# A change to a kernel

A Trainium2 kernel in raw Bass for eight cores. Each change is traced through the code before it is run; then its result is given, and at the end why.

## The reference

~~~python
import math
import jax, jax.numpy as jnp
from jax import lax
import numpy as np
D_MODEL = 1024
BATCH = 4
SEQ = 8192
DEPTH = 1
HEAD_DIM = 64
HEADS_PER_GROUP = 4
DILATED_PATTERNS = ((128, 1), (512, 4), (2048, 16))
N_GROUPS_A = 3
N_HEADS_A = N_GROUPS_A * HEADS_PER_GROUP
ATTN_WIDTH = N_HEADS_A * HEAD_DIM
ATTN_OUT_WIDTH = HEADS_PER_GROUP * HEAD_DIM
ALIBI_SPAN = 8.0
MASK_VALUE = -1e30
CONV_WIDTH = 768
CONV_K = 3
N_BRANCHES = 2
IN_COLS = 3 * ATTN_WIDTH + 3 * CONV_WIDTH + N_BRANCHES * D_MODEL
N_EXPERT_GROUPS = 4
EXPERTS_PER_GROUP = 8
N_EXPERTS = N_EXPERT_GROUPS * EXPERTS_PER_GROUP
TOP_K_WITHIN = 2
EXPERT_FF = 512
RMS_EPS = 1e-6
kernel_name = "hybrid_dilated_attn_shortconv_hmoe_encoder"
def rmsnorm(x, g):
    xf = x.astype(jnp.float32)
    y = xf * lax.rsqrt(jnp.mean(xf * xf, axis=-1, keepdims=True) + RMS_EPS) * g.astype(jnp.float32)
    return y.astype(x.dtype)
def alibi_slopes(n):
    return np.array([2.0 ** (-ALIBI_SPAN * (i + 1) / n) for i in range(n)], dtype=np.float32)
def dilated_window_attention(q, k, v, window, dilation, slopes):
    B, S, H, E = q.shape
    half = window // (2 * dilation)
    blk = half
    L = S // dilation
    nblk = -(-L // blk)
    Lp = nblk * blk
    def strided(a):
        return a.reshape(B, L, dilation, H, E).transpose(0, 2, 1, 3, 4)
    qs = jnp.pad(strided(q), ((0, 0), (0, 0), (0, Lp - L), (0, 0), (0, 0)))
    qs = qs.reshape(B, dilation, nblk, blk, H, E)
    def neighbours(a):
        ap = jnp.pad(strided(a), ((0, 0), (0, 0), (blk, Lp - L + blk), (0, 0), (0, 0)))
        return jnp.concatenate(
            [ap[:, :, s * blk:s * blk + Lp].reshape(B, dilation, nblk, blk, H, E) for s in range(3)],
            axis=3)
    ks = neighbours(k)
    vs = neighbours(v)
    scores = jnp.einsum('bdnqhe,bdnkhe->bdnhqk', qs, ks).astype(jnp.float32) * (E ** -0.5)
    qi = jnp.arange(blk)[:, None]
    kc = jnp.arange(3 * blk)[None, :]
    delta = kc - blk - qi
    key_pos = jnp.arange(nblk)[:, None, None] * blk - blk + kc[None]
    valid = (jnp.abs(delta) <= half)[None] & (key_pos >= 0) & (key_pos < L)
    dist = (jnp.abs(delta) * dilation).astype(jnp.float32)
    scores = scores - slopes.astype(jnp.float32)[:, None, None] * dist
    scores = jnp.where(valid[:, None], scores, MASK_VALUE)
    m = jnp.max(scores, axis=-1, keepdims=True)
    p = jnp.exp(scores - m)
    denom = jnp.sum(p, axis=-1, keepdims=True)
    out = jnp.einsum('bdnhqk,bdnkhe->bdnqhe', p, vs.astype(jnp.float32))
    out = out / jnp.moveaxis(denom, 3, 4)
    lse = jnp.moveaxis((m + jnp.log(denom))[..., 0], 3, 4)
    out = out.reshape(B, dilation, Lp, H, E)[:, :, :L].transpose(0, 2, 1, 3, 4).reshape(B, S, H, E)
    lse = lse.reshape(B, dilation, Lp, H)[:, :, :L].transpose(0, 2, 1, 3).reshape(B, S, H)
    return out, lse
def dilated_attention_mixer(q, k, v):
    B, S, _ = q.shape
    shp = (B, S, N_GROUPS_A, HEADS_PER_GROUP, HEAD_DIM)
    q, k, v = q.reshape(shp), k.reshape(shp), v.reshape(shp)
    slopes = jnp.asarray(alibi_slopes(N_HEADS_A).reshape(N_GROUPS_A, HEADS_PER_GROUP))
    outs, lses = [], []
    for g, (window, dilation) in enumerate(DILATED_PATTERNS):
        o, l = dilated_window_attention(q[:, :, g], k[:, :, g], v[:, :, g], window, dilation, slopes[g])
        outs.append(o)
        lses.append(l)
    outs = jnp.stack(outs, axis=0)
    w = jax.nn.softmax(jnp.stack(lses, axis=0), axis=0)
    merged = jnp.sum(w[..., None] * outs, axis=0)
    return merged.reshape(B, S, ATTN_OUT_WIDTH).astype(q.dtype)
def short_conv_mixer(b_gate, c_gate, x_in, conv_w):
    u = c_gate * x_in
    kern = conv_w.astype(u.dtype)[:, None, :]
    conv = lax.conv_general_dilated(u, kern, window_strides=(1,), padding=((CONV_K // 2, CONV_K // 2),),
                                    dimension_numbers=('NWC', 'WIO', 'NWC'), feature_group_count=CONV_WIDTH)
    return b_gate * conv
def hierarchical_moe(h, w_route_group, b_route_group, w_route_expert, b_route_expert, w1, w3, w2):
    B, S, D = h.shape
    t = h.reshape(B * S, D)
    coarse = (t @ w_route_group).astype(jnp.float32) + b_route_group.astype(jnp.float32)
    fine = (t @ w_route_expert).astype(jnp.float32) + b_route_expert.astype(jnp.float32)
    fine = fine.reshape(-1, N_EXPERT_GROUPS, EXPERTS_PER_GROUP)
    p_group = jax.nn.softmax(coarse, axis=-1)
    g_idx = lax.top_k(coarse, 1)[1][:, 0]
    pg = jnp.take_along_axis(p_group, g_idx[:, None], axis=1)[:, 0]
    fine_sel = jnp.take_along_axis(fine, g_idx[:, None, None], axis=1)[:, 0]
    p_exp = jax.nn.softmax(fine_sel, axis=-1)
    top_vals, top_idx = lax.top_k(p_exp, TOP_K_WITHIN)
    gate_w = pg[:, None] * top_vals / jnp.sum(top_vals, axis=-1, keepdims=True)
    expert_id = g_idx[:, None] * EXPERTS_PER_GROUP + top_idx
    combine = jnp.sum(jax.nn.one_hot(expert_id, N_EXPERTS, dtype=jnp.float32) * gate_w[..., None], axis=1)
    combine = combine.astype(t.dtype)
    out = jnp.zeros_like(t)
    for e in range(N_EXPERTS):
        hid = jax.nn.silu(t @ w1[e]) * (t @ w3[e])
        out = out + combine[:, e:e + 1] * (hid @ w2[e])
    return out.reshape(B, S, D)
def setup_inputs(seed: int = 0) -> dict:
    key = jax.random.key(seed)
    ks = jax.random.split(key, 20)
    f32 = jnp.float32
    D = D_MODEL
    def nrm(k, shape, fan_in):
        return jax.random.normal(k, shape, f32) * (fan_in ** -0.5)
    return {
        "x": jax.random.normal(ks[0], (BATCH, SEQ, D), f32),
        "norm_mix_g": 1.0 + 0.02 * jax.random.normal(ks[1], (DEPTH, D), f32),
        "w_in": nrm(ks[2], (DEPTH, D, IN_COLS), D),
        "b_gate": 0.01 * jax.random.normal(ks[3], (DEPTH, N_BRANCHES * D), f32),
        "conv_w": nrm(ks[4], (DEPTH, CONV_K, CONV_WIDTH), CONV_K),
        "w_attn_out": nrm(ks[5], (DEPTH, ATTN_OUT_WIDTH, D), ATTN_OUT_WIDTH),
        "w_conv_out": nrm(ks[6], (DEPTH, CONV_WIDTH, D), CONV_WIDTH),
        "w_out": nrm(ks[7], (DEPTH, D, D), D),
        "norm_ffn_g": 1.0 + 0.02 * jax.random.normal(ks[8], (DEPTH, D), f32),
        "w_route_group": nrm(ks[9], (DEPTH, D, N_EXPERT_GROUPS), D),
        "b_route_group": 0.01 * jax.random.normal(ks[10], (DEPTH, N_EXPERT_GROUPS), f32),
        "w_route_expert": nrm(ks[11], (DEPTH, D, N_EXPERTS), D),
        "b_route_expert": 0.01 * jax.random.normal(ks[12], (DEPTH, N_EXPERTS), f32),
        "w1": nrm(ks[13], (DEPTH, N_EXPERTS, D, EXPERT_FF), D),
        "w3": nrm(ks[14], (DEPTH, N_EXPERTS, D, EXPERT_FF), D),
        "w2": nrm(ks[15], (DEPTH, N_EXPERTS, EXPERT_FF, D), EXPERT_FF),
        "norm_final_g": 1.0 + 0.02 * jax.random.normal(ks[16], (D,), f32),
    }
def reference(x, norm_mix_g, w_in, b_gate, conv_w, w_attn_out, w_conv_out, w_out, norm_ffn_g,
              w_route_group, b_route_group, w_route_expert, b_route_expert, w1, w3, w2, norm_final_g):
    B, S, D = x.shape
    split_at = [ATTN_WIDTH, 2 * ATTN_WIDTH, 3 * ATTN_WIDTH,
                3 * ATTN_WIDTH + CONV_WIDTH, 3 * ATTN_WIDTH + 2 * CONV_WIDTH, 3 * ATTN_WIDTH + 3 * CONV_WIDTH]
    for l in range(DEPTH):
        h = rmsnorm(x, norm_mix_g[l])
        proj = h @ w_in[l]
        q, k, v, bg, cg, xin, gate_logits = jnp.split(proj, split_at, axis=-1)
        y_a = dilated_attention_mixer(q, k, v) @ w_attn_out[l]
        y_b = short_conv_mixer(bg, cg, xin, conv_w[l]) @ w_conv_out[l]
        gates = jax.nn.sigmoid(gate_logits + b_gate[l]).reshape(B, S, N_BRANCHES, D)
        merged = gates[:, :, 0] * y_a + gates[:, :, 1] * y_b
        x = x + merged @ w_out[l]
        h2 = rmsnorm(x, norm_ffn_g[l])
        x = x + hierarchical_moe(h2, w_route_group[l], b_route_group[l], w_route_expert[l],
                                 b_route_expert[l], w1[l], w3[l], w2[l])
    return rmsnorm(x, norm_final_g)
~~~

## The kernel

This version passes the check below. Parts that the changes do not touch are left out, as marked.

~~~python
import numpy as np
from contextlib import ExitStack
import concourse.bass as bass
import concourse.mybir as mybir
from concourse.bass_utils import run_bass_kernel_spmd
F32 = mybir.dt.float32
BF16 = mybir.dt.bfloat16
I32 = mybir.dt.int32
AF = mybir.ActivationFunctionType
ALU = mybir.AluOpType
AX = mybir.AxisListType
D = 1024
U = 2048
HALO = 1024
EXT = U + 2 * HALO
NT_EXT = EXT // 128
NT_OWN = U // 128
DIL = (1, 4, 16)
NVT = (17, 20, 32)
VT_OFF = (0, 17, 37)
NVT_ALL = 69
NE = 32
FF = 512
IN_COLS = 6656
N_CORES = 8
SEQ = 8192
MASKV = -30000.0
NTOK = 2 * U
# ... lines 29 to 37 stand in the diff
    return r * (NVT[g] // DIL[g]) + kt
ENG = {"pe": "PE", "sp": "SP"}
class Late:
    def __init__(self, fn):
# ... lines 42 to 48 left out
class Buf:
    __slots__ = ("name", "w", "r", "sem", "cnt", "bar")
    def __init__(self, name, bar=True):
        self.name = name
        self.bar = bar
        self.w = None
        self.r = {}
        self.sem = None
        self.cnt = 0
class Sched:
    CE = ("pe", "act", "dve", "pool")
    ALL = ("pe", "act", "dve", "pool", "sp")
    def __init__(self, nc, es):
# ... lines 62 to 64 left out
        self.esem = {e: es.enter_context(nc.semaphore("es_" + e)) for e in self.CE}
# ... lines 66 to 72 left out
    def _wait(self, eng, ev):
        if ev is None:
            return
        sem, val = ev
        if eng == "pe" and sem is self.esem["pe"]:
            return
        key = id(sem)
# ... lines 80 to 82 left out
        self.prog[eng].append(("w", None, sem, val))
# ... lines 84 to 90 left out
    def _commit(self, ev, reads, writes):
        sem, val = ev
        for b in reads:
            b.r[id(sem)] = ev
# ... lines 95 to 97 left out
    def op(self, eng, fns, reads=(), writes=()):
        self._deps(eng, reads, writes)
        if not isinstance(fns, (list, tuple)):
            fns = [fns]
        calls = [f(REC) for f in fns]
        for c in calls[:-1]:
            self.prog[eng].append(("i", c, None, 0))
        self.ecnt[eng] += 1
        sem = self.esem[eng]
        self.prog[eng].append(("i", calls[-1], sem, 1))
        ev = (sem, self.ecnt[eng])
        self._commit(ev, reads, writes)
        self.ninstr += len(fns)
        return ev
    def dma(self, q, fn, reads=(), writes=(), sembuf=None):
        self._deps(q, reads, writes)
        b = sembuf
        if b.sem is None:
            if b.name in self.semcache:
                old = self.semcache[b.name]
                b.sem, b.cnt = old.sem, old.cnt
                self.dma_bufs.remove(old)
            else:
                b.sem = self.es.enter_context(self.nc.semaphore("ds%d" % self.nsem))
                self.nsem += 1
            self.semcache[b.name] = b
            self.dma_bufs.append(b)
        b.cnt += 16
        self.prog[q].append(("i", fn(REC), b.sem, 16))
        ev = (b.sem, b.cnt)
        self._commit(ev, reads, writes)
        return ev
    def replay(self, eng, e):
        for kind, c, sem, inc in self.prog[eng]:
            if kind == "w":
                e.wait_ge(sem, inc)
            elif kind == "f":
                c(e)
            else:
# ... lines 137 to 149 left out
                if sem is not None:
                    ins.then_inc(sem, inc)
# ... lines 152 to 156 left out
    def run(self, eng, fn, reads=()):
        self._deps(eng, reads, ())
        self.prog[eng].append(("f", fn, None, 0))
    def barrier(self):
        for e in self.ALL:
            for x in self.CE:
                if self.ecnt[x] > 0:
                    self._wait(e, (self.esem[x], self.ecnt[x]))
        for b in self.dma_bufs:
            if b.bar:
                for e in self.ALL:
                    self._wait(e, (b.sem, b.cnt))
def build_nc(NU):
    nc = bass.Bass("TRN2", target_bir_lowering=False)
    es_outer = ExitStack()
    with es_outer as es:
        S = Sched(nc, es)
        def din(name, shape):
            return nc.dram_tensor(name, list(shape), F32, kind="ExternalInput").ap()
        x_d = din("x", [NU, EXT, D])
        kb_d = din("kbias", [128, NU * NVT_ALL])
# ... lines 178 to 180 left out
        g1_d = din("norm_mix_g", [128, 8])
        bg_d = din("b_gate", [128, 16])
        cw_d = din("conv_w", [128, 18])
# ... lines 184 to 186 left out
        g2_d = din("norm_ffn_g", [128, 8])
        wrg_d = din("w_route_group", [D, 4])
        brg_d = din("b_route_group", [4])
        wre_d = din("w_route_expert", [D, NE])
        bre_d = din("b_route_expert", [NE])
        wexp_d = din("w_experts", [NE, 128, WROW])
# ... lines 193 to 199 stand in the diff
        x1_d = nc.dram_tensor("x1_rows", [NTOK, D], F32).ap()
        y_d = nc.dram_tensor("y_rows", [NSLOT_T * 128, D], F32).ap()
        out_d = nc.dram_tensor("out", [NU * U, D], F32, kind="ExternalOutput").ap()
        def sb(name, shape, dt):
# ... lines 204 to 210 stand in the diff
        cwcol = sb("cwcol", [128, 6, 3], F32)
        br_bc = sb("br_bc", [128, 36], F32)
        kbias = sb("kbias_sb", [128, NU * NVT_ALL], F32)
        stat_a = sb("stat_a", [128, 64], F32)
        stat_b = sb("stat_b", [128, 64], F32)
        stat_c = sb("stat_c", [128, 64], F32)
        wr_bf = sb("wr_bf", [128, 8, 36], BF16)
        mhalf = sb("mhalf", [128, 1], F32)
        b_const = Buf("const")
        b_constp = Buf("constp")
# ... lines 221 to 225 left out
        def view(off, shape, dt):
            n = 1
            for s_ in shape[1:]:
                n *= s_
            esz = 2 if dt == BF16 else 4
            nb = n * esz
            assert off % 4 == 0 and nb % 4 == 0 and off + nb <= ARENA, (off, nb)
            ap = arena[:, off // 4:(off + nb) // 4]
            if dt != F32:
                ap = ap.bitcast(dt)
            if len(shape) == 3:
                ap = ap.rearrange("p (a b) -> p a b", a=shape[1])
            elif len(shape) == 4:
                ap = ap.rearrange("p (a b c) -> p a b c", a=shape[1], b=shape[2])
            return ap
        KB = 1024
        banks = [es.enter_context(nc.psum_tensor("bank%d" % i, [128, 512], F32)) for i in range(8)]
# ... lines 243 to 260 stand in the diff
            S.op("act", lambda e: e.activation(out=sq_ap, in_=src_ap, func=AF.Square, accum_out=ca),
                 reads=src_bufs, writes=[sq_buf, st])
        def norm_rstd(si):
            st = b_stat[si % 64]
            ca = stat_a[:, si % 64:si % 64 + 1]
            cb = stat_b[:, si % 64:si % 64 + 1]
# ... lines 267 to 273 stand in the diff
            cc = stat_c[:, si % 64:si % 64 + 1]
            S.op("act", lambda e: e.activation(out=xn_ap, in_=src_ap, func=AF.Identity, scale=cc),
                 reads=src_bufs + [st], writes=[xn_buf])
            pt = bank_bf(pbank)
            S.op("pe", [lambda e, c=c: e.transpose(out=pt[:, c, :], in_=xn_ap[:, c * 128:(c + 1) * 128], identity=ident_bf[:, :])
                        for c in range(8)], reads=[xn_buf, b_constp], writes=[pb[pbank]])
# ... lines 280 to 282 left out
        pc = [0]
        def precast(n):
            if pc[0] >= 3 * NE:
                return
            S._wait("pool", (S.esem["pe"], S.ecnt["pe"]))
            while n > 0 and pc[0] < 3 * NE:
                ex, j = divmod(pc[0], 3)
                pc[0] += 1
                n -= 1
                js = slice(j * 4096, (j + 1) * 4096)
                S.dma("pool", lambda e, ex=ex, js=js: e.dma_start(out=wb_d[ex][:, js], in_=wexp_d[ex][:, js]), sembuf=b_wb)
            b_wb.w = (b_wb.sem, b_wb.cnt)
# ... lines 295 to 301 stand in the diff
            xts = [view(64 * KB + i * 4 * KB, [128, D], F32) for i in range(NXS)]
            b_xt = [Buf("xt%d" % i) for i in range(NXS)]
            xns = [view(96 * KB + i * 2 * KB, [128, D], BF16) for i in range(2)]
            b_xn = [Buf("xn%d" % i) for i in range(2)]
            sq = view(100 * KB, [128, D], BF16)
            b_sq = Buf("sq")
            def p1_dma(t):
                S.dma("sp", lambda e: e.dma_start(out=xts[t % NXS], in_=x_d[u, t * 128:(t + 1) * 128, :]),
# ... lines 310 to 315 stand in the diff
            b_wqkv = [Buf("wqkv_%d" % j) for j in range(3)]
            ab_sb = view(A3 + 12 * KB, [128, 6, 512], F32)
            b_ab = Buf("abias")
            def load_qkv(g):
                for j in range(3):
                    S.dma("pool", lambda e, j=j, g=g: e.dma_start(out=wqkv[:, j, :, :].rearrange("p c n -> p (c n)"), in_=wqkv_d[g][j]),
                          writes=[b_wqkv[j]], sembuf=b_wqkv[j])
# ... lines 323 to 326 left out
            for t in range(NT_EXT):
# ... lines 328 to 334 left out
                if t == NT_EXT - NXS:
                    S.dma("sp", lambda e: e.dma_start(out=ab_sb, in_=abias_d.rearrange("p (a b) -> p a b", a=6)), writes=[b_ab], sembuf=b_ab)
            S.barrier()
            q_sb = view(A1, [128, 2, 2, U], BF16)
            k_sb = view(A1 + 16 * KB, [128, 2, EXT], BF16)
            v_sb = view(A1 + 32 * KB, [128, 32, 256], BF16)
            b_q, b_k, b_v = Buf("q"), Buf("k"), Buf("v")
            S.op("dve", [lambda e: e.memset(q_sb[64:128, :, 0, :], 0.0), lambda e: e.memset(q_sb[0:64, :, 1, :], 0.0)], writes=[b_q])
            acc_od = view(128 * KB, [128, 4, U], F32)
            b_acc_od = Buf("acc_od")
            NSL = 4
            pTs = [view(A3 + i * KB, [128, 512], BF16) for i in range(NSL)]
            Ssb = [view(A3 + 4 * KB + i * 2 * KB, [128, 512], F32) for i in range(NSL)]
            b_pT = [Buf("pT%d" % i) for i in range(NSL)]
# ... lines 349 to 351 left out
            def load_wcv(c):
                S.dma("pool", lambda e: e.dma_start(out=wcv[c % 2].rearrange("p j c n -> p (j c n)"), in_=wcv_d[c]),
                      writes=[b_wcv[c % 2]], sembuf=b_wcv[c % 2])
            pbi = 0
            evac_i = 0
# ... lines 357 to 364 stand in the diff
                    if evac_i % 2 == 0:
                        S.op("act", lambda e: e.copy(out=dst, in_=src), reads=reads, writes=writes)
                    else:
                        S.op("dve", lambda e: e.tensor_copy(out=dst, in_=src), reads=reads, writes=writes)
                for c in range(2):
                    for tb in range(4):
                        bk = pbi % 4
                        pbi += 1
                        t0 = HALO + tb * 512
                        S.op("pe", [lambda e, dc=dc, bk=bk, c=c, t0=t0: e.matmul(banks[bk][:, :], lhsT=wqkv[:, 0, dc, c * 128:(c + 1) * 128],
                                                                              rhs=hT[:, dc, t0:t0 + 512], start=(dc == 0), stop=(dc == 7))
                                    for dc in range(8)], reads=[bw[0], b_hT[t0 // 512]], writes=[pb[bk]])
                        S.op("act", lambda e: e.copy(out=q_sb[0:64, c, 0, tb * 512:(tb + 1) * 512], in_=banks[bk][0:64, :]), reads=[pb[bk]], writes=[b_q])
                        S.op("dve", lambda e: e.tensor_copy(out=q_sb[64:128, c, 1, tb * 512:(tb + 1) * 512], in_=banks[bk][64:128, :]), reads=[pb[bk]], writes=[b_q])
                precast(1)
# ... lines 380 to 398 stand in the diff
                    pair = vlist[i0:i0 + 2]
                    fns = []
                    for pi, (r, kt) in enumerate(pair):
                        s0 = HALO + r + dil * (128 * kt - 64)
                        for dc in range(8):
                            fns.append(lambda e, dc=dc, bk=bk, pi=pi, s0=s0: e.matmul(
# ... lines 405 to 416 left out
                def emit_S(i):
                    r, j, kk = steps[i]
                    kt = j + kk
                    bk = 2 + (i % NSL)
                    ks = HALO + r + dil * (128 * kt - 64) - kbase
                    qs = r + dil * 128 * j
                    fns = []
# ... lines 424 to 428 left out
                    sl = i % NSL
# ... lines 430 to 435 left out
                def emit_rest(i):
                    r, j, kk = steps[i]
                    kt = j + kk
                    sl = i % NSL
                    vl = vt_local(g, r, kt)
                    nb = 6 + ((i // 2) % 2)
                    fns = []
# ... lines 443 to 458 stand in the diff
                        src = banks[nb][:, :].rearrange("p (a b) -> p a b", a=4)
                        if g == 0:
                            S.op("dve", lambda e: e.tensor_copy(out=dst, in_=src), reads=[pb[nb]], writes=[b_acc_od])
                        else:
                            S.op("dve", lambda e: e.tensor_tensor(out=dst, in0=dst, in1=src, op=ALU.add), reads=[pb[nb]], writes=[b_acc_od])
                emit_S(0)
                emit_S(1)
                emit_S(2)
                for i in range(len(steps)):
# ... lines 468 to 474 stand in the diff
            ybT = view(A1, [128, 6, U], BF16)
# ... lines 476 to 493 stand in the diff
            c1_sb = [view(A1 + 24 * KB + i * 2 * KB, [128, 512], F32) for i in range(2)]
            u_sb = [view(A1 + 28 * KB + i * 9 * KB, [128, UW], F32) for i in range(2)]
            b_cg = [Buf("cg%d" % i) for i in range(2)]
# ... lines 497 to 510 stand in the diff
                      writes=[b_bun[sl][2]], sembuf=b_bun[sl][2])
                S.dma("pool", lambda e: e.dma_start(out=wg_b[sl].rearrange("p a c n -> p (a c n)"), in_=wgt_d[dcol]),
                      writes=[b_bun[sl][0]], sembuf=b_bun[sl][0])
            def conv_in(c, tb, it):
# ... lines 515 to 518 left out
                t0 = HALO + tb * 512
# ... lines 520 to 552 left out
            def load_xin(ot):
                S.dma("sp", lambda e: e.dma_start(out=acc[ot % 6], in_=x_d[u, HALO + ot * 128:HALO + (ot + 1) * 128, :]),
                      writes=[b_xin[ot % 6]], sembuf=b_xin[ot % 6])
            load_wcv(1)
            S.dma("pool", lambda e: e.dma_start(out=wout_sb.rearrange("p c n -> p (c n)"), in_=wout_d), writes=[b_wout], sembuf=b_wout)
            its = [(c, tb) for c in range(6) for tb in range(4)]
# ... lines 559 to 572 stand in the diff
            def mcol(tok):
                return tok if tok < 1024 else 3072 + (tok - 1024)
            b_mrg = [Buf("mrg%d" % i) for i in range(4)]
            gts = [view(A1 + 24 * KB + i * 2 * KB, [128, 512], F32) for i in range(4)]
            b_gt = [Buf("gt%d" % i) for i in range(4)]
# ... lines 578 to 589 stand in the diff
                    mc = mcol(tb * 512)
                    ps = 4 * (it4 % 2)
                    gs = 2 * (it4 % 2)
                    it4 += 1
                    bYA, bYB, bG0, bG1 = ps, ps + 1, ps + 2, ps + 3
                    S.op("pe", [lambda e, h=h: e.matmul(banks[bYA][:, :], lhsT=wao_b[sl][:, h, :], rhs=attn_T[:, h, blk],
# ... lines 596 to 617 left out
            S.barrier()
# ... lines 619 to 624 left out
            def p4_wout(ot):
                mc = mcol(ot * 128)
                for half in range(2):
                    bk = (ot % 2) * 2 + half
                    hs = slice(half * 512, (half + 1) * 512)
# ... lines 630 to 634 left out
            def p4_rest(ot):
# ... lines 636 to 638 left out
                S.dma("sp", lambda e: e.dma_start(out=xn_d[r0:r0 + 128, :], in_=xns4[i]), reads=[b_xn4[i]], sembuf=b_xn4[i])
                S.dma("sp", lambda e: e.dma_start(out=x1_d[r0:r0 + 128, :], in_=acc[ot % 6]), reads=[b_xin[ot % 6]], sembuf=b_xin[ot % 6])
            def p4_router(ot):
                bk = 6 + (ot % 2)
# ... lines 643 to 652 left out
            for ot in range(NT_OWN):
                if ot + 3 < NT_OWN:
                    p4_wout(ot + 3)
                if ot + 2 < NT_OWN:
                    norm_sq(acc[(ot + 2) % 6], [b_xin[(ot + 2) % 6]], sq4, b_sq4, ot + 2)
                    norm_rstd(ot + 2)
                p4_rest(ot)
                if ot >= 1:
# ... lines 661 to 670 stand in the diff
        tok_i = view(KEEP + 512, [128, NTK], I32)
        tab_i = view(KEEP + 1024, [128, 4], I32)
        b_slot, b_tok, b_tab, b_gate = Buf("slot"), Buf("tok"), Buf("tab"), Buf("gate")
        off = [0]
        def rv(shape, dt=F32):
            n = 1
            for s_ in shape[1:]:
                n *= s_
            nb = (n * (2 if dt == BF16 else 4) + 63) // 64 * 64
            v = view(off[0], shape, dt)
            off[0] += nb
            return v
        rc = rv([128, RC])
        b_rc = Buf("rc")
        S.dma("sp", lambda e: e.dma_start(out=rc, in_=rc_d[:, :]), writes=[b_rc], sembuf=b_rc)
# ... lines 686 to 695 left out
        def dv(fn, rd=(), wr=None):
            S.op("dve", fn, reads=[b_rc] + list(rd), writes=[b_r] if wr is None else [b_r] + list(wr))
# ... lines 698 to 737 left out
        tokp = rv([128, NTK])
        tokf = rv([128, NTK])
        ge = rv([128, NE])
# ... lines 741 to 747 stand in the diff
        LG = [b_log]
        def bc(ap, n):
            return ap.unsqueeze(2).to_broadcast([128, T, n])
        def first_hot(val, mx, n, cw, scr, dst):
# ... lines 752 to 805 left out
        dv(lambda e: e.tensor_scalar(out=ge, in0=ends, scalar1=pcol, scalar2=None, op0=ALU.is_le))
        dv(lambda e: e.tensor_scalar(out=gm1, in0=ends, scalar1=1.0, scalar2=pcol, op0=ALU.add, op1=ALU.is_le))
        dv(lambda e: e.tensor_reduce(out=ek[:, 0:1], in_=ge, axis=AX.X, op=ALU.add))
        dv(lambda e: e.tensor_reduce(out=ek[:, 1:2], in_=gm1, axis=AX.X, op=ALU.add))
        dv(lambda e: e.tensor_tensor(out=gm1, in0=ge, in1=nem, op=ALU.mult))
# ... lines 811 to 819 stand in the diff
            dv(lambda e, hf=hf: e.tensor_tensor(out=Sv[:, hf * 16:(hf + 1) * 16, :], in0=banks[hf][:, :].rearrange("p (t e) -> p t e", e=NE),
                                                in1=offs.unsqueeze(1).to_broadcast([128, 16, NE]), op=ALU.add), [pb[hf]])
        for kk, Ex in ((0, E1), (1, E2)):
            dv(lambda e, Ex=Ex: e.tensor_tensor(out=SE, in0=Sv, in1=Ex, op=ALU.mult))
            dv(lambda e, kk=kk: e.tensor_reduce(out=slot_f[:, kk, :], in_=SE, axis=AX.X, op=ALU.add))
# ... lines 825 to 831 left out
        for kk, (Bx, Ax) in ((0, (Boh, Aoh)), (1, (Boh2, Aoh2))):
# ... lines 833 to 855 left out
        S.barrier()
# ... lines 857 to 872 left out
        NYS = 4
# ... lines 874 to 877 left out
        def ring_load(j):
            def go(e):
                regs["ld"] = (S.reg(e, "ld_e", tab_i[j:j + 1, 0:1], NE - 1), S.reg(e, "ld_s", tab_i[j:j + 1, 2:3], (RING - 1) * WB, 1024),
                              S.reg(e, "ld_c", tab_i[j:j + 1, 3:4], 1) if j > 0 else None)
            S.run("sp", go, reads=[b_tab])
            S.dma("sp", lambda e: e.dma_start(out=Late(lambda: ring_at(regs["ld"][1], 0, WROW)),
                                              in_=Late(lambda: wb_d[bass.ds(regs["ld"][0], 1)].rearrange("a p n -> p (a n)")),
                                              cond=Late(lambda: regs["ld"][2])),
                  reads=[b_wb], writes=[b_ring[j % RING]], sembuf=b_ring[j % RING])
        def gather(j):
            S.dma("pool", lambda e: e.indirect_dma_start(out=xg[j % NXG], out_offset=None, in_=xn_d,
                                                         in_offset=bass.IndirectOffsetOnAxis(ap=tok_i[:, j:j + 1], axis=0)),
                  reads=[b_tok], writes=[b_xg[j % NXG]], sembuf=b_xg[j % NXG])
# ... lines 891 to 916 left out
        def m_down(j):
            for hf in range(2):
                bk = 4 + 2 * (j % 2) + hf
                S.op("pe", [lambda e, fc=fc, hf=hf, bk=bk: e.matmul(banks[bk][:, :], lhsT=hT2[j % 2][:, fc, :],
                                                                    rhs=Late(lambda: ring_at(regs["pe%d" % (j % 2)], 8192 + fc * 1024 + hf * 512, 512)),
                                                                    start=(fc == 0), stop=(fc == 3)) for fc in range(4)],
                     reads=[b_hT2[j % 2], b_ring[j % RING]], writes=[pb[bk]])
                dst = ys[j % NYS][:, hf * 512:(hf + 1) * 512]
                if hf == 0:
                    S.op("act", lambda e, bk=bk, dst=dst: e.copy(out=dst, in_=banks[bk][:, :]), reads=[pb[bk]], writes=[b_ys[j % NYS]])
                else:
# ... lines 928 to 936 stand in the diff
                gather(j + 3)
            if j < NJ:
                m_A(j)
            if j >= 1:
                m_hT(j - 1)
            if j < NJ:
                m_B(j)
            if j + 1 < NJ:
# ... lines 945 to 952 stand in the diff
        S.dma("sp", lambda e: e.dma_start(out=gF, in_=gf_d.partition_broadcast(128)), writes=[b_gF], sembuf=b_gF)
        NC_ = 6
        yas = [view(4 * KB + i * 4 * KB, [128, D], F32) for i in range(NC_)]
# ... lines 956 to 964 left out
        def c_load(t):
            i = t % NC_
            S.dma("sp", lambda e: e.dma_start(out=xrs[i], in_=x1_d[t * 128:(t + 1) * 128, :]), writes=[b_xr[i]], sembuf=b_xr[i])
            S.dma("pool", lambda e: e.indirect_dma_start(out=yas[i], out_offset=None, in_=y_d,
                                                         in_offset=bass.IndirectOffsetOnAxis(ap=slot_i[:, 0, t:t + 1], axis=0)),
                  reads=[b_slot], writes=[b_ya[i]], sembuf=b_ya[i])
            S.dma("pool", lambda e: e.indirect_dma_start(out=ybs[i], out_offset=None, in_=y_d,
                                                         in_offset=bass.IndirectOffsetOnAxis(ap=slot_i[:, 1, t:t + 1], axis=0)),
                  reads=[b_slot], writes=[b_yb2[i]], sembuf=b_yb2[i])
# ... lines 974 to 984 left out
        for t in range(T):
            if t + 1 < T:
                c_add(t + 1)
            sl = t % 4
            cc = stat_c[:, t:t + 1]
            S.op("dve", lambda e, t=t, sl=sl, cc=cc: e.scalar_tensor_tensor(out=ost[sl], in0=xrs[t % NC_], scalar=cc, in1=gF, op0=ALU.mult, op1=ALU.mult),
                 reads=[b_xr[t % NC_], b_stat[t], b_gF], writes=[b_ost[sl]])
            S.dma("sp", lambda e, t=t, sl=sl: e.dma_start(out=out_d[t * 128:(t + 1) * 128, :], in_=ost[sl]),
                  reads=[b_ost[sl]], sembuf=b_ost[sl])
            if t + NC_ - 1 < T:
                c_load(t + NC_ - 1)
        for b in S.dma_bufs:
            S._wait("sp", (b.sem, b.cnt))
# ... lines 998 to 1020 left out
        for kk in range(2):
# ... lines 1022 to 1027 left out
def key_bias(unit_start, seq_len):
    kb = np.zeros((128, NVT_ALL), dtype=np.float32)
    p = np.arange(128)
    for g in range(3):
        dil = DIL[g]
# ... lines 1033 to 1039 left out
def route_consts():
    rc = np.zeros((128, RC), dtype=np.float32)
    a = np.arange(128)
    rc[:, 0:128] = a[:, None] < a[None, :]
    rc[:, 128:256] = a[None, :]
    rc[:, 256:288] = 128.0 * np.arange(32)
# ... lines 1046 to 1051 stand in the diff
    units_per_seq = Sx // U
    xp = np.zeros((B, Sx + 2 * HALO, D), dtype=np.float32)
    xp[:, HALO:HALO + Sx] = x
    rows = lambda w, c: w.reshape(c, 128, -1).transpose(1, 0, 2)
    con = np.ascontiguousarray
    shared = {k: weights[k] for k in ("w_route_group", "b_route_group", "w_route_expert", "b_route_expert", "norm_final_g")}
# ... lines 1058 to 1067 left out
    we[:, :, 8192:] = weights["w2"].reshape(NE, 4, 128, D).transpose(0, 2, 1, 3).reshape(NE, 128, 4096)
    shared["w_experts"] = we
    shared["norm_mix_g"] = np.ascontiguousarray(weights["norm_mix_g"].reshape(8, 128).T)
    shared["norm_ffn_g"] = np.ascontiguousarray(weights["norm_ffn_g"].reshape(8, 128).T)
    shared["b_gate"] = np.ascontiguousarray(weights["b_gate"].reshape(16, 128).T)
# ... lines 1073 to 1081 stand in the diff
        xs = np.zeros((NU, EXT, D), dtype=np.float32)
        kb = np.zeros((128, NU * NVT_ALL), dtype=np.float32)
        for uu in range(NU):
# ... lines 1085 to 1102 left out
    return np.concatenate(outs, axis=0).reshape(B, Sx, D)
# ... lines 1104 to 1115 left out
~~~

## The check

Each version is built for the chip and then run in the instruction-level simulator with its race detector on. The run must end, and the outputs must be finite and agree with the reference within bounds. A version can fail by a data race, a semaphore race, a deadlock, NaN or inf, wrong values, a read of memory that it has not written, or a refusal by the build. The simulator fills memory that was never written with NaN and refuses most reads of bytes that still belong to an earlier tile.

## Change 1, to the kernel above

~~~diff
--- before.py
+++ after.py
@@ -29,9 +29,9 @@
 NTT = NTOK // 128
 NSLOT_T = 95
 NTK = 96
-RING = 4
+RING = 6
 WROW = 12288
-RC = 128 + 128 + 32 + 4 + 8 + 1
+RC = 128 + 128 + 32 + 4 + 8 + 1 + 5
 def sl_(start, step, n=128):
     return slice(start, start + (n - 1) * step + 1, step)
 def vt_local(g, r, kt):
@@ -193,7 +193,6 @@
         gf_d = din("norm_final_g", [D])
         ident_d = din("ident", [128, 128])
         abias_d = din("abias", [128, 3 * 2 * 4 * 128])
-        shift_d = din("shiftI", [128, 128])
         rc_d = din("rconst", [128, RC])
         wb_d = nc.dram_tensor("w_bf", [NE, 128, WROW], BF16).ap()
         xn_d = nc.dram_tensor("xn_rows", [NTOK, D], BF16).ap()
@@ -204,7 +203,6 @@
             return es.enter_context(nc.sbuf_tensor(name, list(shape), dt))
         ident_bf = sb("ident_bf", [128, 128], BF16)
         ones_bf = sb("ones_bf", [128, 64], BF16)
-        shiftI = sb("shiftI_sb", [128, 128], F32)
         g1col = sb("g1col", [128, 8], F32)
         g2col = sb("g2col", [128, 8], F32)
         bgate = sb("bgate", [128, 16], F32)
@@ -243,18 +241,23 @@
         pb = [Buf("bank%d" % i) for i in range(8)]
         def bank_bf(i):
             return banks[i][:, :].bitcast(BF16).rearrange("p (c n) -> p c n", c=8)
-        S.dma("pool", lambda e: e.dma_start(out=ident_bf[:, :], in_=ident_d[:, :]), writes=[b_constp], sembuf=b_constp)
-        S.dma("sp", lambda e: e.dma_start(out=shiftI[:, :], in_=shift_d[:, :]), writes=[b_const], sembuf=b_const)
-        S.dma("sp", lambda e: e.dma_start(out=g1col[:, :], in_=g1_d[:, :]), writes=[b_const], sembuf=b_const)
-        S.dma("sp", lambda e: e.dma_start(out=g2col[:, :], in_=g2_d[:, :]), writes=[b_const], sembuf=b_const)
-        S.dma("sp", lambda e: e.dma_start(out=bgate[:, :], in_=bg_d[:, :]), writes=[b_const], sembuf=b_const)
-        S.dma("sp", lambda e: e.dma_start(out=cwcol[:, :, :], in_=cw_d.rearrange("p (c k) -> p c k", k=3)), writes=[b_const], sembuf=b_const)
-        S.dma("sp", lambda e: e.dma_start(out=br_bc[:, 0:4], in_=brg_d.partition_broadcast(128)), writes=[b_const], sembuf=b_const)
-        S.dma("sp", lambda e: e.dma_start(out=br_bc[:, 4:36], in_=bre_d.partition_broadcast(128)), writes=[b_const], sembuf=b_const)
-        S.dma("sp", lambda e: e.dma_start(out=kbias[:, :], in_=kb_d[:, :]), writes=[b_const], sembuf=b_const)
-        S.dma("pool", lambda e: e.dma_start(out=wr_bf[:, :, 0:4], in_=wrg_d.rearrange("(c p) n -> p c n", p=128)), writes=[b_constp], sembuf=b_constp)
-        S.dma("pool", lambda e: e.dma_start(out=wr_bf[:, :, 4:36], in_=wre_d.rearrange("(c p) n -> p c n", p=128)), writes=[b_constp], sembuf=b_constp)
-        S.op("dve", [lambda e: e.memset(ones_bf[:, :], 1.0), lambda e: e.memset(mhalf[:, :], -0.5)], writes=[b_const])
+        b_ones = Buf("ones")
+        def load_consts():
+            for q, b, dst, src in (
+                    ("sp", b_const, g1col[:, :], g1_d[:, :]),
+                    ("sp", b_const, g2col[:, :], g2_d[:, :]),
+                    ("sp", b_const, bgate[:, :], bg_d[:, :]),
+                    ("sp", b_const, cwcol[:, :, :], cw_d.rearrange("p (c k) -> p c k", k=3)),
+                    ("sp", b_const, br_bc[:, 0:4], brg_d.partition_broadcast(128)),
+                    ("sp", b_const, br_bc[:, 4:36], bre_d.partition_broadcast(128)),
+                    ("sp", b_const, kbias[:, :], kb_d[:, :]),
+                    ("pool", b_constp, ident_bf[:, :], ident_d[:, :]),
+                    ("pool", b_constp, wr_bf[:, :, 0:4], wrg_d.rearrange("(c p) n -> p c n", p=128)),
+                    ("pool", b_constp, wr_bf[:, :, 4:36], wre_d.rearrange("(c p) n -> p c n", p=128))):
+                S.dma(q, lambda e, dst=dst, src=src: e.dma_start(out=dst, in_=src), sembuf=b)
+            for b in (b_const, b_constp):
+                b.w = (b.sem, b.cnt)
+        S.op("dve", [lambda e: e.memset(ones_bf[:, :], 1.0), lambda e: e.memset(mhalf[:, :], -0.5)], writes=[b_ones])
         def norm_sq(src_ap, src_bufs, sq_ap, sq_buf, si):
             st = b_stat[si % 64]
             ca = stat_a[:, si % 64:si % 64 + 1]
@@ -267,7 +270,7 @@
             cc = stat_c[:, si % 64:si % 64 + 1]
             S.op("pool", lambda e: e.tensor_scalar(out=cb, in0=ca, scalar1=1.0 / D, scalar2=1e-6, op0=ALU.mult, op1=ALU.add),
                  reads=[], writes=[st])
-            S.op("pool", lambda e: e.tensor_tensor(out=cc, in0=cb, in1=mhalf[:, 0:1], op=ALU.pow), reads=[b_const], writes=[st])
+            S.op("pool", lambda e: e.tensor_tensor(out=cc, in0=cb, in1=mhalf[:, 0:1], op=ALU.pow), reads=[b_ones], writes=[st])
             return cc, st
         def norm_fin(src_ap, src_bufs, gcol, dst_ap, dst_buf, xn_ap, xn_buf, si, pbank):
             st = b_stat[si % 64]
@@ -295,7 +298,8 @@
         logits = view(200 * KB, [128, NTT, 36], F32)
         b_log = Buf("logits")
         for u in range(NU):
-            S.barrier()
+            if u > 0:
+                S.barrier()
             hT = view(0, [128, 8, EXT], BF16)
             b_hT = [Buf("hT%d" % t) for t in range(8)]
             NXS = 8
@@ -310,6 +314,8 @@
                       writes=[b_xt[t % NXS]], sembuf=b_xt[t % NXS])
             for t in range(NXS - 1):
                 p1_dma(t)
+                if u == 0 and t == 3:
+                    load_consts()
             A1 = 64 * KB
             A3 = 160 * KB
             wqkv = view(A1 + 48 * KB, [128, 3, 8, 256], BF16)
@@ -357,8 +363,9 @@
             for g in range(3):
                 dil = DIL[g]
                 bw = b_wqkv
-                kblocks = list(range(8)) if g == 2 else list(range(1, 7))
-                kbase = kblocks[0] * 512
+                kbase = HALO - 64 * dil
+                klen = U + 128 * dil
+                kblocks = [(kbase + o, min(512, klen - o)) for o in range(0, klen, 512)]
                 def evac(dst, src, reads, writes):
                     nonlocal evac_i
                     evac_i += 1
@@ -380,19 +387,18 @@
                 for c in range(2):
                     if c == 1:
                         precast(1)
-                    for kbk in kblocks:
+                    for t0, kn in kblocks:
                         bk = pbi % 4
                         pbi += 1
-                        t0 = kbk * 512
-                        S.op("pe", [lambda e, dc=dc, bk=bk, c=c, t0=t0: e.matmul(banks[bk][:, :], lhsT=wqkv[:, 1, dc, c * 128:(c + 1) * 128],
-                                                                              rhs=hT[:, dc, t0:t0 + 512], start=(dc == 0), stop=(dc == 7))
-                                    for dc in range(8)], reads=[bw[1], b_hT[kbk]], writes=[pb[bk]])
-                        evac(k_sb[:, c, t0 - kbase:t0 - kbase + 512], banks[bk][:, :], [pb[bk]], [b_k])
+                        S.op("pe", [lambda e, dc=dc, bk=bk, c=c, t0=t0, kn=kn: e.matmul(banks[bk][:, 0:kn], lhsT=wqkv[:, 1, dc, c * 128:(c + 1) * 128],
+                                                                              rhs=hT[:, dc, t0:t0 + kn], start=(dc == 0), stop=(dc == 7))
+                                    for dc in range(8)], reads=[bw[1]] + b_hT[t0 // 512:(t0 + kn - 1) // 512 + 1], writes=[pb[bk]])
+                        evac(k_sb[:, c, t0 - kbase:t0 - kbase + kn], banks[bk][:, 0:kn], [pb[bk]], [b_k])
                 nkt = NVT[g] // dil
                 vlist = [(r, kt) for r in range(dil) for kt in range(nkt)]
                 precast(1)
                 for i0 in range(0, len(vlist), 2):
-                    if i0 == 8 + 4 * g:
+                    if i0 in (8, 16):
                         precast(1)
                     bk = pbi % 4
                     pbi += 1
@@ -443,16 +449,15 @@
                     for hp in range(2):
                         for h in (hp, 2 + hp):
                             fns.append(lambda e, h=h, hp=hp, nb=nb: e.matmul(
-                                banks[nb][64 * hp:64 * hp + 64, h * 128:(h + 1) * 128], lhsT=v_sb[:, vl, h * 64:(h + 1) * 64],
+                                banks[nb][64 * hp:64 * hp + 64, (h // 2) * 128:(h // 2 + 1) * 128], lhsT=v_sb[:, vl, h * 64:(h + 1) * 64],
                                 rhs=pTs[sl][:, h * 128:(h + 1) * 128], start=(kk == 0 and h == hp), stop=(kk == 1),
                                 skip_group_check=True, tile_position=(0, 64 * hp)))
                     for hp in range(2):
-                        op_ = 64 - 64 * hp
-                        fns.append(lambda e, hp=hp, op_=op_, nb=nb: e.matmul(
-                            banks[nb][op_:op_ + 64, :].rearrange("p (a b n) -> p a b n", a=2, b=2)[:, :, hp, :], lhsT=ones_bf[:, :],
+                        fns.append(lambda e, hp=hp, nb=nb: e.matmul(
+                            banks[nb][64 * hp:64 * hp + 64, 256:512].rearrange("p (a n) -> p a n", a=2), lhsT=ones_bf[:, :],
                             rhs=pTs[sl].rearrange("p (a b n) -> p a b n", a=2, b=2)[:, :, hp, :],
-                            start=False, stop=(kk == 1), skip_group_check=True, tile_position=(0, op_)))
-                    S.op("pe", fns, reads=[b_pT[sl], b_v, b_const], writes=[pb[nb]])
+                            start=False, stop=(kk == 1), skip_group_check=True, tile_position=(0, 64 * hp)))
+                    S.op("pe", fns, reads=[b_pT[sl], b_v, b_ones], writes=[pb[nb]])
                     if kk == 1:
                         qs = r + dil * 128 * j
                         dst = acc_od[:, :, sl_(qs, dil)]
@@ -468,7 +473,7 @@
                     if i + 3 < len(steps):
                         emit_S(i + 3)
                     emit_rest(i)
-                    if i % 10 == 9:
+                    if i % 7 == 5:
                         precast(1)
             S.barrier()
             attn_T = view(A3, [128, 2, U], BF16)
@@ -476,18 +481,11 @@
             b_attn, b_yb = Buf("attn_T"), Buf("ybT")
             def attn_norm(tb):
                 blk = slice(tb * 512, (tb + 1) * 512)
-                for hp in range(2):
-                    dn = acc_od[64 - 64 * hp:128 - 64 * hp, hp:hp + 3:2, blk]
-                    S.op("act", lambda e, dn=dn: e.activation(out=dn, in_=dn, func=AF.Ln), writes=[b_acc_od])
-                for hp in range(2):
-                    dn = acc_od[64 - 64 * hp:128 - 64 * hp, hp:hp + 3:2, blk]
-                    S.op("act", lambda e, dn=dn: e.activation(out=dn, in_=dn, func=AF.Exp, scale=-1.0), writes=[b_acc_od])
-                for h in range(4):
-                    hs = slice(64 * (h % 2), 64 * (h % 2) + 64)
-                    S.op("pe", lambda e, h=h: e.matmul(banks[7][:, :], lhsT=shiftI[:, :], rhs=acc_od[:, h, blk], start=True, stop=True),
-                         reads=[b_acc_od, b_const], writes=[pb[7]])
-                    S.op("dve", lambda e, h=h, hs=hs: e.tensor_tensor(out=attn_T[hs, h // 2, blk], in0=acc_od[hs, h, blk], in1=banks[7][hs, :], op=ALU.mult),
-                         reads=[pb[7], b_acc_od], writes=[b_attn])
+                dn = acc_od[:, 2:4, blk]
+                S.op("act", lambda e: e.activation(out=dn, in_=dn, func=AF.Ln), writes=[b_acc_od])
+                S.op("act", lambda e: e.activation(out=dn, in_=dn, func=AF.Exp, scale=-1.0), writes=[b_acc_od])
+                S.op("dve", lambda e: e.tensor_tensor(out=attn_T[:, :, blk], in0=acc_od[:, 0:2, blk], in1=dn, op=ALU.mult),
+                     reads=[b_acc_od], writes=[b_attn])
             UW = U + 2
             cg_sb = [view(A3 + 36 * KB + i * 2 * KB, [128, 512], F32) for i in range(2)]
             cge = view(A3 + 22 * KB, [128, 4], F32)
@@ -497,14 +495,15 @@
             b_cge = Buf("cge")
             b_u = [Buf("u%d" % i) for i in range(2)]
             b_c1 = [Buf("c1_%d" % i) for i in range(2)]
-            b_bun = [[Buf("bun%d_%d" % (i, j)) for j in range(3)] for i in range(2)]
-            wg_b = [view(A3 + 8 * KB + i * 7 * KB, [128, 2, 8, 128], BF16) for i in range(2)]
-            wao_b = [view(A3 + 12 * KB + i * 7 * KB, [128, 2, 128], BF16) for i in range(2)]
-            wco_b = [view(A3 + 12 * KB + 512 + i * 7 * KB, [128, 6, 128], BF16) for i in range(2)]
+            bo = [A3 + 8 * KB, A3 + 15 * KB, A3 + 24 * KB, A3 + 31 * KB]
+            b_bun = [[Buf("bun%d_%d" % (i, j)) for j in range(3)] for i in range(4)]
+            wg_b = [view(o, [128, 2, 8, 128], BF16) for o in bo]
+            wao_b = [view(o + 4 * KB, [128, 2, 128], BF16) for o in bo]
+            wco_b = [view(o + 4 * KB + 512, [128, 6, 128], BF16) for o in bo]
             wout_sb = view(A1 + 47 * KB, [128, 8, D], BF16)
             b_wout = Buf("wout")
             def load_bundle(dcol):
-                sl = dcol % 2
+                sl = dcol % 4
                 S.dma("pool", lambda e: e.dma_start(out=wao_b[sl].rearrange("p c n -> p (c n)"), in_=wao_d[dcol]),
                       writes=[b_bun[sl][1]], sembuf=b_bun[sl][1])
                 S.dma("pool", lambda e: e.dma_start(out=wco_b[sl].rearrange("p c n -> p (c n)"), in_=wco_d[dcol]),
@@ -559,14 +558,14 @@
             for it, (c, tb) in enumerate(its):
                 if tb == 1 and 1 <= c < 5:
                     load_wcv(c + 1)
-                if c == 5 and tb == 1:
-                    load_bundle(0)
+                if c == 5 and tb in (0, 2):
+                    load_bundle(tb // 2)
                 conv_in(c, tb, it)
                 if it > 0:
                     conv_out(*its[it - 1], it - 1)
                 if 4 <= it < 8:
                     attn_norm(it - 4)
-                if it % 2 == 1:
+                if it % 2 == 1 and it < 20:
                     precast(1)
             conv_out(*its[-1], len(its) - 1)
             S.barrier()
@@ -578,12 +577,13 @@
             for ot in range(5):
                 load_xin(ot)
             it4 = 0
+            load_bundle(2)
             for dcol in range(8):
-                sl = dcol % 2
-                if dcol + 1 < 8:
-                    load_bundle(dcol + 1)
+                sl = dcol % 4
+                if dcol + 3 < 8:
+                    load_bundle(dcol + 3)
                 for tb in range(4):
-                    if tb % 2 == 1:
+                    if tb == 1:
                         precast(1)
                     blk = slice(tb * 512, (tb + 1) * 512)
                     oblk = slice(HALO + tb * 512, HALO + (tb + 1) * 512)
@@ -661,10 +661,13 @@
                     p4_router(ot - 1)
                 if ot >= 1 and ot + 4 < NT_OWN:
                     load_xin(ot + 4)
+                if ot in (4, 8, 12):
+                    precast(1)
             p4_router(NT_OWN - 1)
+        assert pc[0] == 3 * NE
         T = NTT
         S.barrier()
-        KEEP = 140 * KB
+        KEEP = 198 * KB
         w1v = view(KEEP, [128, T], F32)
         w2v = view(KEEP + 128, [128, T], F32)
         slot_i = view(KEEP + 256, [128, 2, T], I32)
@@ -741,7 +744,8 @@
         gm1 = rv([128, NE])
         nem = rv([128, NE])
         ek = rv([128, 4])
-        ek_i = rv([128, 4], I32)
+        cmp6 = rv([128, 5])
+        q6 = rv([128, 1])
         assert off[0] <= KEEP, off[0]
         coarse = logits[:, :, 0:4]
         fine = logits[:, :, 4:36].rearrange("p t (g e) -> p t g e", g=4)
@@ -811,9 +815,9 @@
         dv(lambda e: e.tensor_reduce(out=ek[:, 2:3], in_=gm1, axis=AX.X, op=ALU.add))
         dv(lambda e: e.tensor_tensor(out=ek[:, 3:4], in0=ek[:, 0:1], in1=ek[:, 1:2], op=ALU.not_equal))
         dv(lambda e: e.tensor_scalar(out=ek[:, 0:1], in0=ek[:, 0:1], scalar1=float(NE - 1), scalar2=None, op0=ALU.min))
-        dv(lambda e: e.tensor_copy(out=ek_i, in_=ek))
-        dv(lambda e: e.tensor_single_scalar(out=ek_i[:, 2:3], in_=ek_i[:, 2:3], scalar=RING - 1, op=ALU.bitwise_and))
-        dv(lambda e: e.tensor_copy(out=ek[:, 2:3], in_=ek_i[:, 2:3]))
+        dv(lambda e: e.tensor_scalar(out=cmp6, in0=rc[:, 301:306], scalar1=ek[:, 2:3], scalar2=None, op0=ALU.is_le))
+        dv(lambda e: e.tensor_reduce(out=q6, in_=cmp6, axis=AX.X, op=ALU.add))
+        dv(lambda e: e.scalar_tensor_tensor(out=ek[:, 2:3], in0=q6, scalar=-float(RING), in1=ek[:, 2:3], op0=ALU.mult, op1=ALU.add))
         dv(lambda e: e.tensor_scalar(out=ek[:, 2:3], in0=ek[:, 2:3], scalar1=float(2 * WROW), scalar2=None, op0=ALU.mult))
         S.op("dve", lambda e: e.tensor_copy(out=tab_i, in_=ek), reads=[b_r], writes=[b_tab])
         for hf in range(2):
@@ -928,9 +932,10 @@
                     S.op("dve", lambda e, bk=bk, dst=dst: e.tensor_copy(out=dst, in_=banks[bk][:, :]), reads=[pb[bk]], writes=[b_ys[j % NYS]])
             S.dma("sp", lambda e: e.dma_start(out=y_d[j * 128:(j + 1) * 128, :], in_=ys[j % NYS]), reads=[b_ys[j % NYS]], sembuf=b_ys[j % NYS])
         NJ = NSLOT_T
-        for j in range(3):
+        for j in range(RING - 1):
             ring_load(j)
-            gather(j)
+            if j < 3:
+                gather(j)
         m_xT(0)
         for j in range(NJ + 1):
             if j + 3 < NJ:
@@ -945,8 +950,8 @@
                 m_xT(j + 1)
             if j >= 1:
                 m_down(j - 1)
-            if j + 3 < NJ:
-                ring_load(j + 3)
+            if j + RING - 1 < NJ:
+                ring_load(j + RING - 1)
         S.barrier()
         gF = view(0, [128, D], F32)
         b_gF = Buf("gF")
@@ -1046,6 +1051,7 @@
     rc[:, 288:292] = [4, 3, 2, 1]
     rc[:, 292:300] = [8, 7, 6, 5, 4, 3, 2, 1]
     rc[:, 300] = a
+    rc[:, 301:306] = RING * np.arange(1, 6)
     return rc
 def make_core_inputs(x, weights, n_cores, NU, seq_len):
     B, Sx, _ = x.shape
@@ -1073,9 +1079,6 @@
     shared["conv_w"] = np.ascontiguousarray(weights["conv_w"].reshape(3, 6, 128).transpose(2, 1, 0).reshape(128, 18))
     shared["ident"] = np.eye(128, dtype=np.float32)
     shared["abias"] = alibi_tables()
-    sh = np.zeros((128, 128), dtype=np.float32)
-    sh[(np.arange(128) + 64) % 128, np.arange(128)] = 1.0
-    shared["shiftI"] = sh
     shared["rconst"] = route_consts()
     maps = []
     for c in range(n_cores):
~~~

### Trace

**Step 1. Hunks in order.**
1. `RING` 4→6, `RC` +5.
2. `shift_d`/`shiftI` are removed.
3. Constant loads move into `load_consts()`. The memsets now write a new `b_ones`.
4. `pow` reads `b_ones`.
5. The barrier at u=0 goes.
6. `load_consts()` is called after `p1_dma(3)`.
7. K blocks become `(t0, kn)` pairs and `kbase` changes.
8. The PV and ones outputs in banks 6/7 get a new layout.
9. The `precast` cadence changes.
10. `attn_norm` drops the PE shift.
11. Bundles get four slots.
12. `KEEP` 140→198 KB.
13. The ring index is taken modulo 6 through `cmp6`, `q6`.
14. Ring lookahead is 5.

**Step 2. Constants without the first barrier.** Which phase-1 ops need constants?
- `norm_rstd` reads `mhalf` with `b_ones`, written by the DVE memset op before it.
- The transposes name `b_constp`, and `load_consts` runs during the first seven `p1_dma` calls, before the t loop records any norm. `b_constp.w` is then (sem, 48) and `b_const.w` is (sem, 112).
- The seven `sp` loads share one semaphore, but the waited value is the total. The Trainium skill's DMA page warns that an intermediate value of a shared semaphore tells nothing. Here only the full sum is awaited, and the destinations are disjoint.
- The read of `g1col` stands in lines 280 to 282, which are left out, so its `reads` cannot be checked.
- From the barrier after phase 1 onward, every engine has waited for both buffers, and also for the DVE memset count.

**Step 3. K projection.** Do the block edges match the readers?
- g=0: `kbase` 960, `klen` 2176, blocks 960, 1472, 1984, 2496 (512 each) and (3008, 128). The `b_hT` slice for the first is [1:3], for the last 3008//512=5 to 3135//512=6, so [5:7].
- g=1: 768, 2560, five full blocks.
- g=2: 0, 4096, eight blocks.
- `emit_S` takes `ks = HALO + r + dil*(128*kt-64) - kbase` = r + 128·dil·kt. Last column read: g=0 2048+127=2175; g=1 3+2048+508=2559; g=2 15+2048+2032=4095. Each is exactly `klen`-1, so every column read was written by the same group.
- Bank use is at most 512 fp32 columns.

**Step 4. Banks 6 and 7.** Does a start flag clear something live?
- At kk=0: h=0 starts on partitions 0-63, columns 0-127; h=2 follows without start at 128-255; h=1 starts on 64-127; h=3 follows. The ones matmuls then write 256-511 of each half with `start=False`.
- By the Trainium skill's PSUM page a start clears the bank's bits in the written quadrants only. Each half is cleared once, before its other writes, and those find clear bits and overwrite. At kk=1 every bit is set and everything adds.
- The ones output for hp now lands on the same half as its values, with `tile_position=(0, 64*hp)` equal to the output's start partition. The moving shape [128,2,128] matches the output [64,2,128]. Part a of the `(a b n)` view is head 2a+hp, which is value slot h//2.

**Step 5. `attn_norm`.** `acc_od[:, 0:2]` holds numerators for head pairs and `[:, 2:4]` denominators, on matching partitions. Previously `attn_T[hs, h // 2, blk]` took head h; the new whole-tile multiply gives the same placement. Ln, Exp and the multiply are chained through `b_acc_od`. Both inputs are SBUF from partition 0. All four slots are written for g=0 by copy, then added to. The removed bank 7 accesses take no other wait with them, because the DVE op still names `b_acc_od`.

**Step 6. Bundle space.** One bundle is 4096+512+1536 = 6144 bytes. Relative to A3 the slots are 8-14, 15-21, 24-30 and 31-37 KB.
- `cg_sb` is 36-40 KB. Slot 3 overlaps `cg_sb[0]` by 1 KB. Does it overlap in time? `load_bundle(3)` is issued at dcol=0, after the barrier that follows the last `conv_out`. That barrier orders it.
- During the conv only bundles 0 and 1 load (c=5, tb 0 and 2), into 8-21 KB. `attn_T` ends at 8 KB and `cge` is at 22 KB. `ab_sb` (12-24 KB) was last read before the earlier barrier.
- The place of `wcv` is left out, but slots 2 and 3 load only after the conv barrier, when it is dead.
- `acc` is also placed in left-out lines. Six 4 KB tiles in one run do not fit between A3+24 KB and the logits at A3+40 KB.
- Slot reuse: at dcol=1, bundle 4 goes to slot 0, whose readers were dcol=0; `writes=[b_bun[0][..]]` waits for them. Last: dcol=4 loads 7 into slot 3, read at dcol=3.

**Step 7. The assertion `pc[0] == 3 * NE`.** Is 96 reached?
- Per group: one after Q, one at c=1, one before V, two at i0 = 8 and 16 (lists of 17, 20, 32 all reach 16), and i%7==5 for 32 steps gives 5, 12, 19, 26: four. That is nine, so 27 per unit.
- Conv: odd `it` below 20, ten. Phase 3: eight. Phase 4: three. The sum is 48 per unit, 96 for two. The function's own cap forbids more. The assertion holds exactly.
- The `pe` wait in `precast` refers to already recorded PE ops only, so it closes no cycle.

**Step 8. `KEEP` at 198 KB.** w1v, w2v, slot_i end at +512, tok_i at +896, tab_i at +1040; logits start at +2048. No overlap. The old use of 196-200 KB by `cg_sb` lies before barriers.

**Step 9. Modulo 6.** `cmp6` compares 6, 12, 18, 24, 30 ≤ rank; for rank 5 the sum is 0, for 6 it is 1 giving index 0, for 31 it is 5 giving 1, for 32 it is 5 giving 2. All are exact in fp32. The per-partition scalar and the immediate -6.0 are ordinary operands. The `dv` ops are chained by `b_r`, and columns 301-305 are filled by `route_consts` within RC = 306. The largest offset, 5·24576, meets the `S.reg` limit `(RING - 1) * WB`, if WB is the byte size of a row.

**Step 10. Ring order.** Priming loads 0-4 and gathers 0-2. At j=0, load 5 takes `b_ring[5]`, fresh. At j=1, load 6 reuses `b_ring[0]` after `m_down(0)` was recorded, so it waits for tile 0's PE reads. The physical slot is chosen by rank: rank q at tile j+5 overwrites rank q-6, which, if rank grows by at most one per tile, was last used no later than tile j-1. That is the tile awaited, and PE completes matmuls in order. At j=89, load 94 is last. A skipped load leaves its weights from an earlier tile, which PE already awaited.

**Step 11. Space for six slots.** Six rows take 144 KB. The placement of `ring_at`, `xg` and `ys` is in lines 857 to 877, left out. The old layout held 96 KB of ring plus the rest below 140 KB if it lay below `KEEP`, so at most 44 KB of others; 144+44 = 188 KB, under 198. Whether the offsets follow `RING` cannot be seen.

**Step 12. Weighing.** No printed line yields a failure. The riskiest new access is the write of a ring slot five tiles ahead; `writes=[b_ring[j % RING]]` closes it. Remaining doubt is in the hidden `g1col` read and the hidden ring placement. The forecast is a pass.

Verdict before the run: it passes the check (chance of passing: 84 in 100).

### Result

The version passed the check. It also gave the right result on a Trainium2 chip.

## Why change 1 passed

A near version produced NaN or inf:

~~~text
NonfiniteError: w_bf has 1048576 nan elements, 66.66666666666666%
~~~

From that version to this one:

~~~diff
--- before.py
+++ after.py
@@ -662,7 +662,8 @@
                 if ot >= 1 and ot + 4 < NT_OWN:
                     load_xin(ot + 4)
-                if ot in (5, 10):
+                if ot in (4, 8, 12):
                     precast(1)
             p4_router(NT_OWN - 1)
+        assert pc[0] == 3 * NE
         T = NTT
         S.barrier()
~~~

The riskiest count is how many bf16 cast DMAs fill `wb_d`. It needs `3 * NE` = 96, and `ring_load` later reads those rows.

In the printed lines each attention group calls `precast(1)` nine times: three fixed calls, two at `i0 in (8, 16)` and four at `i % 7 == 5` over 32 steps. That gives 27 per unit. The conv loop adds 10, the `dcol` loop 8, and `if ot in (4, 8, 12)` adds 3. The sum is 48 per unit and 96 for two units (`NTOK = 2 * U`).

The near version had `if ot in (5, 10)`, so 47 per unit and 94 in all. Pieces 94 and 95 are `divmod` (31, 1) and (31, 2). That leaves two of the three 4096-column pieces of expert 31 unwritten: 2 · 4096 · 128 = 1048576 elements, and 1048576 of 128 · 12288 = 1572864 is 66.67%. This is exactly the message.

The deciding rule comes from the code: every piece must be issued before it is read, and `assert pc[0] == 3 * NE` now checks that at build time. NaN is the simulator's fill. On a chip the bytes would be whatever lay there (not run).

The trace in hindsight. The forecast was right, and step 7 decided it: it recounts 27, 10, 8 and 3 per unit and reaches 96, the count on which the near version fell short. Steps 2, 6 and 11 rested in part on left-out lines: the read of `g1col`, the places of `wcv` and `acc`, and the ring placement. Step 6 closed slots 2 and 3 against `wcv`, but not slot 1, which now loads during the conv at `c == 5`, `tb == 2`. The pass settles these doubts for the simulated schedule, and the correct chip result agrees for that run; the hidden lines themselves remain unseen.

To carry over. When a change moves background copies that are issued one at a time from many loops, run every loop by hand and compare the total with the number of pieces that a later phase reads.
